# A change to a kernel

A Trainium2 kernel in raw Bass. Each change is traced through the code before it is run; then its result is given, and at the end why.

## The inputs

From the reference program:

~~~python
D_MODEL = 1024
BATCH = 1
SEQ = 512
DEPTH = 2
DEC_BATCH = 1
DEC_SEQ = 1024
PAST_LEN = 128
HEAD_DIM = 64
A_HEADS = 8
A_KV_HEADS = 2
A_GROUP = A_HEADS // A_KV_HEADS
WINDOW = 128
BLOCK = 128
N_BUCKETS = 32
MAX_DIST = 128
B_HEADS = 4
B_NOPE = 64
B_ROPE = 32
B_V = 64
Q_RANK = 192
KV_RANK = 128
ROPE_THETA = 10000.0
Q_BLOCK = 128
C_HEADS = 4
GRID_W = 64
KH_MAX = 8
KW = 16
A_W = A_HEADS * HEAD_DIM
A_KV_W = A_KV_HEADS * HEAD_DIM
B_W = B_HEADS * B_V
C_W = C_HEADS * HEAD_DIM
MIX_W = A_W + B_W + C_W
IN_SIZES = (A_W, A_KV_W, A_KV_W, A_W,
            Q_RANK, KV_RANK, B_ROPE, B_W,
            C_W, C_W, C_W, C_W)
IN_W = sum(IN_SIZES)
DEEPNORM_ALPHA = (2 * DEPTH) ** 0.25
DEEPNORM_BETA = (8 * DEPTH) ** -0.25
LN_EPS = 1e-5
RMS_EPS = 1e-6
NEG = -1e30
kernel_name = 'hybrid_parallel_heads_encoder'
_drawn_inputs = setup_inputs
def setup_inputs(seed: int = 0) -> dict:
    key = jax.random.key(seed)
    ks = jax.random.split(key, 20)
    f32 = jnp.float32
    nrm = lambda k, shape: jax.random.normal(k, shape, dtype=f32)
    col_scale = jnp.concatenate([
        jnp.full((n,), DEEPNORM_BETA if i in (2, 10) else 1.0, dtype=f32)
        for i, n in enumerate(IN_SIZES)])
    return {
        'x_prompt': nrm(ks[0], (BATCH, SEQ, D_MODEL)),
        'x_sample': nrm(ks[1], (DEC_BATCH, DEC_SEQ, D_MODEL)),
        'ln_in_g': 1.0 + 0.02 * nrm(ks[2], (D_MODEL,)),
        'ln_in_b': 0.02 * nrm(ks[3], (D_MODEL,)),
        't5_table': 0.1 * nrm(ks[4], (N_BUCKETS, A_HEADS)),
        'w_in': nrm(ks[5], (DEPTH, D_MODEL, IN_W)) * (D_MODEL ** -0.5) * col_scale,
        'w_uq': nrm(ks[6], (DEPTH, Q_RANK, B_HEADS * (B_NOPE + B_ROPE))) * (Q_RANK ** -0.5),
        'q_norm_g': 1.0 + 0.02 * nrm(ks[7], (DEPTH, Q_RANK)),
        'kv_norm_g': 1.0 + 0.02 * nrm(ks[8], (DEPTH, KV_RANK)),
        'w_uk': nrm(ks[9], (DEPTH, KV_RANK, B_HEADS * B_NOPE)) * (KV_RANK ** -0.5),
        'w_uv': nrm(ks[10], (DEPTH, KV_RANK, B_HEADS * B_V)) * (KV_RANK ** -0.5) * DEEPNORM_BETA,
        'sink': 0.5 * nrm(ks[11], (DEPTH, A_HEADS)),
        'rpb': 0.1 * nrm(ks[12], (DEPTH, C_HEADS, 2 * KH_MAX - 1, 2 * KW - 1)),
        'w_out': nrm(ks[13], (DEPTH, MIX_W, D_MODEL)) * (MIX_W ** -0.5) * DEEPNORM_BETA,
        'ln_g': 1.0 + 0.02 * nrm(ks[14], (DEPTH, D_MODEL)),
        'ln_b': 0.02 * nrm(ks[15], (DEPTH, D_MODEL)),
    }
def setup_inputs(seed=0):
    import zlib
    import numpy as np
    out = dict(_drawn_inputs(seed))
    spreads = {}
    factors = {'ln_in_g': 2.79,
     'ln_in_b': 2.975,
     't5_table': 8.0,
     'w_uq': 7.892,
     'q_norm_g': 8.0,
     'kv_norm_g': 8.0,
     'w_uk': 8.0,
     'w_uv': 6.987,
     'sink': 64.0,
     'rpb': 8.0,
     'w_out': 3.045}
    for name, (base, spread) in spreads.items():
        noise = np.random.default_rng([zlib.crc32(name.encode()), seed]).standard_normal(out[name].shape)
        drawn = base * np.exp(spread * noise) if base else spread * noise
        out[name] = __import__('jax').numpy.asarray(drawn.astype(out[name].dtype))
    for name, factor in factors.items():
        out[name] = (out[name] * factor).astype(out[name].dtype)
    return out
~~~

## The kernel

This version passes the check below. Parts that the changes do not touch are left out, as marked.

~~~python
from contextlib import ExitStack
import numpy as np
import concourse.bass as bass
from concourse import mybir
F32 = mybir.dt.float32
F32R = mybir.dt.float32r
BF16 = mybir.dt.bfloat16
ALU = mybir.AluOpType
ACT = mybir.ActivationFunctionType
AX = mybir.AxisListType
P = 128
DM = 1024
KC = DM // P
DEPTH = 2
SEQ_LEN = (512, 1024)
NTILES = tuple(n // P for n in SEQ_LEN)
TMAX = max(SEQ_LEN)
NTMAX = TMAX // P
ALPHA = (2 * DEPTH) ** 0.25
LN_EPS, RMS_EPS = 1e-5, 1e-6
BIG = 1e30
HD = 64
A_HEADS, A_KV = 8, 2
WINDOW, N_BUCKETS, MAX_DIST = 128, 32, 128
B_HEADS, NOPE, ROPE, Q_RANK, KV_RANK = 4, 64, 32, 192, 128
BD = NOPE + ROPE
C_HEADS, GRID_W, KH, KW = 4, 64, 8, 16
ROPE_THETA = 10000.0
A_SCALE, B_SCALE = HD ** -0.5, BD ** -0.5
WI_AQ, WI_AK, WI_AV, WI_BG = 0, 512, 640, 1632
WI_CQ, WI_CK, WI_CV, WI_CG = 1888, 2144, 2400, 2656
IN_W = 2912
H_AG, H_BG, H_CG, H_AV, H_BT, H_CV = 0, 512, 768, 1024, 1152, 1504
H_W = 1760
BT_KV, BT_KR = Q_RANK, Q_RANK + KV_RANK
UW = 256
IN_UNITS = ("ck", "aq0", "aq1", "ak", "cq", "t0", "t1", "t2", "t3", "t5", "t4", "t6")
UNITS = IN_UNITS + ("o0", "o1", "o2", "o3")
NU = len(UNITS)
TOKEN_UNITS = {
# ... lines 41 to 48 left out
WIN_COL = (0, 8, 24, 32)
WIN_TYPE = (0, 1, 1, 2)
TOEP_OFF = (0, -8, -16)
TOEP_ROWS, TOEP_COLS = 23, 64
class Numbered:
    def __init__(self, keys):
        self.number = {k: i + 1 for i, k in enumerate(keys)}
        self.total = len(self.number)
    def __getitem__(self, key):
        return self.number[key]
class BankUses:
    def __init__(self):
        self.taken, self.freed = [0] * 8, [0] * 8
        self.at = {}
    def take(self, key, bank):
        self.at[key] = (bank, self.taken[bank], self.freed[bank])
        self.taken[bank] += 1
        if key[0] not in ("S", "PT", "fill"):
            self.freed[bank] += 1
    def __getitem__(self, key):
        return self.at[key]
def a_units(s):
    return [("A", qt, kv, t) for t in range(4) for qt in range(NTILES[s]) for kv in range(A_KV)]
def c_units(s):
    return [("C", 2 * hp + h, 4 * rb + b) for rb in range(NTILES[s] // 4) for hp in range(2) for b in range(4)
            for h in range(2)]
def b_units(s):
    return [("B", qt, h) for qt in range(NTILES[s]) for h in range(B_HEADS)]
def units_of(phase, s):
    return {"A": a_units, "C": c_units, "B": b_units}[phase](s)
def key_tiles(u, s):
    if u[0] == "A":
        return min(u[1] + 2, NTILES[s]) - max(u[1] - 1, 0)
    if u[0] == "C":
        return 2 if s == 0 else 3
    return NTILES[s]
def halves_of(u, s):
    n = key_tiles(u, s)
    return [range(c, min(c + 4, n)) for c in range(0, n, 4)]
def feature_order(s, u):
    return [(c, j) for c in range(SEQ_LEN[s] // 512) for j in range(1 if u == "ak" else 2)]
def latent_order(s):
    NT = NTILES[s]
    return [x for t in range(NT + 2) for x in (("latT", t), ("bq", t - 2)) if 0 <= x[1] < NT]
def out_order(s):
    NT = NTILES[s]
    return [(u, t) for u in range(2) for t in range(NT)] + [(u, t) for t in range(NT) for u in (2, 3)]
def pe_steps(ph, s):
    n = len(units_of(ph, s))
    pair = 1 if ph == "B" else 2
    lags = (("S", 0), ("T", 2), ("V", 3)) if ph == "B" else (("S", 0), ("T", 1), ("V", 2))
    steps = [(kind, pair * (j - lag) + k) for j in range(n // pair + lags[-1][1]) for kind, lag in lags
             for k in range(pair) if 0 <= j - lag < n // pair]
    if ph in FILLERS:
        steps.insert(steps.index(("T", 0)), ("fill", 0))
    return steps
LAG_T, LAG_FIN = 2, 5
FILLERS = {"A": 8}
def encoder_kernel(nc, ins, y_out):
    (x_in, ln_in_g, ln_in_b, t5_table, w_in, w_uq, q_norm_g, kv_norm_g, w_uk, w_uv, sink, rpb,
     w_out, ln_g, ln_b, c_ident, c_onehot, c_pen, c_mask, c_cos, c_sin) = ins
    t5row = nc.dram_tensor("t5row", (A_HEADS, 512), F32, kind="Internal").ap()
    rpb_pad = nc.dram_tensor("rpb_pad", (DEPTH, C_HEADS, TOEP_ROWS, TOEP_COLS), F32, kind="Internal").ap()
    rpb_col = nc.dram_tensor("rpb_col", (C_HEADS, 3, 16, TOEP_ROWS, 32), F32, kind="Internal").ap()
    rpb_tile = nc.dram_tensor("rpb_tile", (2, C_HEADS, 3, P, 384), F32, kind="Internal").ap()
    cg_dram = nc.dram_tensor("cg_dram", (TMAX, 256), F32, kind="Internal").ap()
    cv_dram = nc.dram_tensor("cv_dram", (TMAX, 256), F32, kind="Internal").ap()
    ctx = ExitStack()
    def sb(name, shape, dt=F32, stack=None):
        return (stack or ctx).enter_context(nc.sbuf_tensor(name, shape, dt))
    def sem(name):
        return ctx.enter_context(nc.semaphore(name))
    with ctx:
        ident = sb("ident", [P, P])
        hT = sb("hT", [P, NTMAX, H_W])
# ... lines 124 to 184 left out
        psum = ctx.enter_context(nc.psum_tensor("psum", [P, 8, 512], F32))
        bank = [psum[:, b, :] for b in range(8)]
        S_WIDE = [(0, 1), (2, 3)]
        uses = BankUses()
        mm = [0]
        def take_mm(key):
            uses.take(key, mm[0] % 4)
            mm[0] += 1
        for s, NT in enumerate(NTILES):
# ... lines 194 to 204 left out
            for ph in "ACB":
                if ph == "B":
# ... lines 207 to 215 left out
                    for t in range(NT):
                        uses.take(("bqT", s, t), 6 + t % 2)
                U = units_of(ph, s)
                for kind, i in pe_steps(ph, s):
                    if kind == "fill":
                        uses.take(("fill", s, ph), 7)
                    elif kind == "S" and ph == "B" and s == 1:
                        for c in range(2):
                            uses.take(("S", s, U[i], c), S_WIDE[i % 2][c])
                    elif kind == "S":
                        uses.take(("S", s, U[i], 0), i % 4)
                    elif kind == "T":
                        for hf in range(len(halves_of(U[i], s))):
                            uses.take(("PT", s, U[i], hf), 4 + half_no % 2)
                            half_no += 1
                    elif i % 4 == 3:
                        uses.take(("O", s, ph, i // 4), 6 + o_no % 2)
                        o_no += 1
            for t in range(NT):
                for hf in range(2):
                    uses.take(("oT", s, t, hf), 4 + (2 * t + hf) % 4)
            for u, t in out_order(s):
                take_mm(("out", s, u, t))
        def halves(s, ph):
            return [(u, hf) for u in units_of(ph, s) for hf in range(len(halves_of(u, s)))]
# ... lines 241 to 246 left out
        def copied_by_act(s, u, hf):
            return half_index[s, (u, hf)] % 2 == 0
        all_units = [(s, u) for s in range(2) for ph in "ACB" for u in units_of(ph, s)]
        all_groups = [(s, ph, g) for s in range(2) for ph in "ACB" for g in range(len(units_of(ph, s)) // 4)]
        bank_full = [sem(f"bank{b}_full") for b in range(8)]
        bank_free = [sem(f"bank{b}_free") for b in range(8)]
        xin_loaded = [sem(f"xin{i}_loaded") for i in range(NTMAX)]
        w_loaded = [sem(f"w_half{i}_loaded") for i in range(2)]
        w_hi_done = [sem(f"w_half{i}_high") for i in range(2)]
# ... lines 256 to 272 left out
        lnp_loaded, y_stored = sem("lnp_loaded"), sem("y_stored")
        z_loaded = [sem(f"z{i}_loaded") for i in range(NTMAX)]
        ln_stat, ln_sqrt, ln_coef, ln_norm, ln_out = (sem("ln_" + n) for n in ("stat", "sqrt", "coef", "norm", "out"))
        ln_gain, ln_last, pre_gain, pre_gb = sem("ln_gain"), sem("ln_last"), sem("pre_gain"), sem("pre_gb")
        dve_step, pool_step = sem("dve_step"), sem("pool_step")
        layer_done, layer_go = sem("layer_done"), sem("layer_go")
# ... lines 279 to 296 left out
        biasC_no = Numbered([(s, u) for s in range(2) for u in c_units(s)])
        ln_no = Numbered([(s, t) for s in range(2) for t in range(NTILES[s])])
        qtok_no = lat_no = ln_no
        b_hi_no = Numbered([x for s in range(2) for x in [("latT", s, t) for t in range(NTILES[s])] +
                            [("bk", s, h, c) for h in range(B_HEADS) for c in range(SEQ_LEN[s] // 512)] +
                            [("bqT", s, t) for t in range(NTILES[s])]])
        def last_use(s, u):
            if u[0] == "o":
                return ("out", s, int(u[1]), NTILES[s] - 1)
            if u in TOKEN_UNITS:
                return (u, s, NTILES[s] - 1)
            return (u, s, 0 if u == "ak" else 1, SEQ_LEN[s] // 512 - 1)
        def weight_parts(i, hf):
            u, k = UNITS[i], slice(4 * hf, 4 * hf + 4)
            hi, lo = w_hi[:, i % 2, k, :], w_lo[:, i % 2, k, :]
            if u[:2] != "aq":
                w = P if u == "ak" else UW
                return [(w_stage[:, hf, :, 0:w], hi[:, :, 0:w], lo[:, :, 0:w])]
            src = w_stage[:, hf, :, :].rearrange("p k (g h n) -> p k g h n", g=2, h=2)
            hi, lo = (x.rearrange("p k (h g n) -> p k h g n", g=2, h=2) for x in (hi, lo))
            return [(src[:, :, :, j, :], hi[:, :, j, :, :], lo[:, :, j, :, :]) for j in range(2)]
        def split_low(eng, s, i, hf):
            eng.wait_ge(w_hi_done[hf], split_no[s, UNITS[i]])
            for src, hi, lo in weight_parts(i, hf):
                last = eng.tensor_tensor(lo, src, hi.bitcast(F32), ALU.subtract)
            last.then_inc(w_split[hf], 1)
        def wait_full(eng, key):
            b, n, _ = uses[key]
            eng.wait_ge(bank_full[b], n + 1)
            return bank[b]
        def wait_read(eng, key):
            b, _, n = uses[key]
            eng.wait_ge(bank_free[b], n + 1)
        def wait_free(eng, key):
            b, _, n = uses[key]
            if n:
                eng.wait_ge(bank_free[b], n)
            return bank[b]
        def full(key):
            return bank_full[uses[key][0]]
        def free(key):
            return bank_free[uses[key][0]]
        def reversed_keys(ap, k0, n):
            return ap[:, 383 - k0:(383 - k0 - n) if k0 + n < 384 else None:-1]
        def b_scores(s, i):
            return psum[:, 2 * (i % 2):2 * (i % 2) + 2, :] if s else psum[:, i % 4:i % 4 + 1, :]
        def gate_slice(s, ph, g):
            if ph == "B":
                return hT[:, g, H_BG:H_BG + 256].rearrange("p (q k n) -> p q k n", q=2, k=2)
            u = units_of(ph, s)[4 * g]
            if ph == "A":
                _, qt, _, t = u
                return hT[:, qt:qt + 2, H_AG:H_AG + 512].rearrange("p q (k n) -> p q k n", k=2)[:, :, :, 64 * t:64 * t + 64]
            _, h, w = u
            return hT[:, w:w + 2, H_CG + 64 * h:H_CG + 64 * h + 128].rearrange("p q (k n) -> p q k n", k=2)
        x_place = [qA[:, t, :] for t in range(4)] + [qkC[:, 2, :], qkC[:, 3, :], kA[:, :], qA[:, 0, :]]
        pre_bufs = [qA[:, t, :] for t in range(NTILES[0])] + [hT[:, t, 0:DM] for t in range(NTILES[1])]
        block = ctx.enter_context(nc.Block())
        def q_tile(t):
            return slice(t * P, (t + 1) * P)
        def win(ap, s, w):
            rb, b = divmod(w, 4)
            return ap.rearrange("p (r c) -> p r c", c=GRID_W)[:, 8 * rb:8 * rb + 8, 16 * b:16 * b + 16]
# ... lines 360 to 394 left out
        def _(pe):
# ... lines 396 to 399 left out
            def products(key, out, pairs):
                for n, (w, x) in enumerate(pairs):
                    last = nc.tensor.matmul(out, w, x, start=(n == 0), stop=(n == len(pairs) - 1))
                last.then_inc(full(key), 1)
            def transposes(s, kind, t):
                for hf in range(2):
                    key = (kind, s, t, hf)
                    ps = wait_free(pe, key)
                    for j in range(4):
                        c = 4 * hf + j
                        src = x_place[t][:, c * P:(c + 1) * P] if kind == "xT" else hT[:, t, c * P:(c + 1) * P]
                        last = nc.tensor.transpose(ps[:, j * P:(j + 1) * P], src, ident[:, :])
                    last.then_inc(full(key), 1)
            def wait_parts(s, kind, t0):
                for t in (t0 + 2, t0 + 3):
                    for hf in range(2):
                        wait_read(pe, (kind, s, t, hf))
            def in_feature(s, i, u, between=None):
                slot = i % 2
                for n, (c, j) in enumerate(feature_order(s, u)):
                    if between:
                        between(n)
                    wh = w_hi[:, slot, :, j * P:(j + 1) * P]
                    wl = w_lo[:, slot, :, j * P:(j + 1) * P]
                    ps = wait_free(pe, (u, s, j, c))
                    tok = slice(512 * c, 512 * (c + 1))
                    products((u, s, j, c), ps[:, :],
                             [p for k in range(KC) for p in ((wh[:, k], x_hi[:, k, tok]), (wh[:, k], x_lo[:, k, tok]),
                                                             (wl[:, k], x_hi[:, k, tok]))])
            def in_token(s, i, u):
                slot = i % 2
                for t in range(NTILES[s]):
                    ps = wait_free(pe, (u, s, t))
                    xh, xl = x_hi[:, :, q_tile(t)], x_lo[:, :, q_tile(t)]
                    products((u, s, t), ps[:, 0:UW],
                             [p for k in range(KC) for p in ((xh[:, k], w_hi[:, slot, k, :]), (xh[:, k], w_lo[:, slot, k, :]),
                                                             (xl[:, k], w_hi[:, slot, k, :]))])
# ... lines 437 to 467 left out
            def keep_warm(s, ph):
                ps = wait_free(pe, ("fill", s, ph))
                for n in range(FILLERS[ph]):
                    last = nc.tensor.matmul(ps[:, 0:P], ident[:, :], ident[:, :], start=True, stop=True)
                last.then_inc(full(("fill", s, ph)), 1)
            def wait_copied(s, half):
                if copied_by_act(s, *half):
                    pe.wait_ge(pt_act, pt_act_no[s, half])
                else:
                    pe.wait_ge(pt_dve, pt_dve_no[s, half])
            def transpose_probs(s, i, u):
                pe.wait_ge(probs_done, probs_no[s, u])
                src = pB[:, i % 3, :] if u[0] == "B" else pAC[:, i % 3, :]
                for hf, chunks in enumerate(halves_of(u, s)):
                    ps = wait_free(pe, ("PT", s, u, hf))
                    before = half_index[s, (u, hf)] - 2
                    if before >= 0:
                        wait_copied(s, half_list[s][before])
                    for c in chunks:
                        last = nc.tensor.transpose(ps[:, (c % 4) * P:(c % 4 + 1) * P], src[:, c * P:(c + 1) * P], ident[:, :])
                    last.then_inc(full(("PT", s, u, hf)), 1)
            def values(s, i, u):
                okey = ("O", s, u[0], i // 4)
                b = uses[okey][0]
                if i % 4 == 0:
                    wait_free(pe, okey)
# ... lines 494 to 512 left out
                if i % 4 == 3:
                    last.then_inc(bank_full[b], 1)
            with pe.Fori(0, DEPTH) as layer:
                for s, NT in enumerate(NTILES):
                    def x_tiles(tiles):
                        for t in tiles:
                            if s:
                                pe.wait_ge(xin_loaded[t], 16)
                            transposes(s, "xT", t)
                    def rest_of_x(n):
                        if s and n in (1, 2):
                            x_tiles((2 * n + 2, 2 * n + 3))
                        if n % 2 == 0:
                            wait_parts(s, "xT", 2 * n)
# ... lines 527 to 534 left out
                    for ph in "ACB":
                        U = units_of(ph, s)
# ... lines 537 to 570 left out
        def _(act):
            def norm_rows(sems, buf, k):
                act.wait_ge(sems[2], k + 1)
                nc.scalar.activation(buf, buf, ACT.Identity, bias=ln_nm[:, k:k + 1], scale=ln_rs[:, k:k + 1]).then_inc(sems[3], 1)
            def norm_sqrt(sems, k):
                act.wait_ge(sems[0], k + 1)
                nc.scalar.activation(ln_sd[:, k:k + 1], ln_mv[:, k, 1:2], ACT.Sqrt, bias=eps[:, 0:1]).then_inc(sems[1], 1)
            def norm_steps(sems, bufs, k):
                for n, buf in enumerate(bufs):
                    norm_sqrt(sems, k + n)
                    if n:
                        norm_rows(sems, bufs[n - 1], k + n - 1)
            act.wait_ge(pre_mem, 2)
            def store_x(n):
                dst = y_out[0][0, n * P:(n + 1) * P, :] if n < 4 else y_out[1][0, (n - 4) * P:(n - 3) * P, :]
                act.wait_ge(pre_ln[4], n + 1)
                act.dma_start(dst, pre_bufs[n]).then_inc(pre_y, 16)
# ... lines 588 to 599 left out
            def high_part(kind, s, t):
                for hf in range(2):
                    key = (kind, s, t, hf)
                    ps = wait_full(act, key)
                    if kind == "oT" and hf == 1:
                        nc.scalar.activation(x_hi[:, 4:6, q_tile(t)], ps[:, 0:256].rearrange("p (c n) -> p c n", c=2), ACT.Copy)
                        nc.scalar.activation(win(x_hi[:, 6, :], s, t), ps[:, 256:384].rearrange("p (r c) -> p r c", c=16), ACT.Copy)
                        last = nc.scalar.activation(win(x_hi[:, 7, :], s, t), ps[:, 384:512].rearrange("p (r c) -> p r c", c=16), ACT.Copy)
                    else:
                        last = nc.scalar.activation(x_hi[:, 4 * hf:4 * hf + 4, q_tile(t)],
                                                    ps[:, :].rearrange("p (c n) -> p c n", c=4), ACT.Copy)
                    last.then_inc(x_hi_done, 1)
# ... lines 612 to 625 left out
            def pt_copy(s, u):
                for hf, chunks in enumerate(halves_of(u, s)):
                    if copied_by_act(s, u, hf):
                        ps = wait_full(act, ("PT", s, u, hf))
                        n = len(chunks) * P
                        nc.scalar.activation(pt_sb[:, half_index[s, (u, hf)] % 4, 0:n], ps[:, 0:n], ACT.Copy).then_inc(pt_act, 1)
            layer_ln = (ln_stat, ln_sqrt, ln_coef, ln_norm)
            def norm_last_rows(s):
                t, k = NTILES[s] - 1, ln_no[s, NTILES[s] - 1] - 1
                norm_sqrt(layer_ln, k)
                norm_rows(layer_ln, hT[:, t - 1, 0:DM], k - 1)
                norm_rows(layer_ln, hT[:, t, 0:DM], k)
            with act.Fori(0, DEPTH) as layer:
                pieces = [0, 0]
                def split_high(s, i):
                    u = UNITS[i]
                    if i >= 2:
                        wait_full(act, last_use(s, UNITS[i - 2]))
                    elif s:
                        wait_full(act, last_use(0, UNITS[NU - 2 + i]))
                    for hf in range(2):
                        pieces[hf] += weight_pieces(u)
                        act.wait_ge(w_loaded[hf], 16 * pieces[hf])
                        for src, hi, _ in weight_parts(i, hf):
                            last = nc.scalar.activation(hi, src, ACT.Copy)
                        last.then_inc(w_hi_done[hf], 1)
                for s, NT in enumerate(NTILES):
# ... lines 653 to 698 left out
                    for ph in "ACB":
                        U = units_of(ph, s)
# ... lines 701 to 734 left out
                    split_high(s, NU - 1)
                    norm_steps(layer_ln, [hT[:, t, 0:DM] for t in range(NT - 1)], ln_no[s, 0] - 1)
                    if s:
                        norm_last_rows(s)
# ... lines 739 to 741 left out
        def _(dve):
            chain = [0, pre_step]
            def link(ins):
                chain[0] += 1
                ins.then_inc(chain[1], 1)
                dve.wait_ge(chain[1], chain[0])
            def norm_stats(sems, buf, k):
                nc.vector.bn_stats(ln_st[:, k, 0:6], buf[:, 0:512])
                link(nc.vector.bn_stats(ln_st[:, k, 6:12], buf[:, 512:1024]))
                nc.vector.bn_aggr(ln_mv[:, k, :], ln_st[:, k, :]).then_inc(sems[0], 1)
            def norm_coef(sems, k):
                dve.wait_ge(sems[1], k + 1)
                link(nc.vector.reciprocal(ln_rs[:, k:k + 1], ln_sd[:, k:k + 1]))
                nc.vector.tensor_scalar(ln_nm[:, k:k + 1], ln_mv[:, k, 0:1], ln_rs[:, k:k + 1], -1.0,
                                        ALU.mult, ALU.mult).then_inc(sems[2], 1)
            def norm_gain(norm, gain, buf, k):
                dve.wait_ge(norm, k + 1)
                nc.vector.tensor_tensor(buf, buf, qkC[:, 0, :], ALU.mult).then_inc(gain, 1)
            nc.vector.memset(eps[:, 0:1], LN_EPS).then_inc(pre_mem, 1)
            nc.vector.memset(eps[:, 1:2], RMS_EPS).then_inc(pre_mem, 1)
            for n in range(14):
# ... lines 763 to 774 left out
                if n > 1:
                    if n == 2:
                        dve.wait_ge(pre_gb, 16 * 2)
                    norm_gain(pre_ln[3], pre_gain, pre_bufs[n - 2], n - 2)
            chain[:] = [0, dve_step]
            def low_part(kind, s, t):
                for hf in range(2):
                    key = (kind, s, t, hf)
                    dve.wait_ge(x_hi_done, xh_no[kind, s, t, hf])
                    ps = bank[uses[key][0]]
                    if kind == "oT" and hf == 1:
                        parts = [(ps[:, 0:256].rearrange("p (c n) -> p c n", c=2), x_hi[:, 4:6, q_tile(t)], x_lo[:, 4:6, q_tile(t)])]
                        parts += [(ps[:, 256 + 128 * j:384 + 128 * j].rearrange("p (r c) -> p r c", c=16),
                                   win(x_hi[:, 6 + j, :], s, t), win(x_lo[:, 6 + j, :], s, t)) for j in range(2)]
                    else:
                        c = slice(4 * hf, 4 * hf + 4)
                        parts = [(ps.rearrange("p (c n) -> p c n", c=4), x_hi[:, c, q_tile(t)], x_lo[:, c, q_tile(t)])]
                    for whole, hi, lo in parts:
                        last = nc.vector.tensor_tensor(lo, whole, hi.bitcast(F32), ALU.subtract)
                    last.then_inc(free(key), 1)
# ... lines 795 to 819 left out
            def pt_copy(s, u):
                for hf, chunks in enumerate(halves_of(u, s)):
                    if not copied_by_act(s, u, hf):
                        ps = wait_full(dve, ("PT", s, u, hf))
                        n = len(chunks) * P
                        nc.vector.tensor_copy(pt_sb[:, half_index[s, (u, hf)] % 4, 0:n], ps[:, 0:n]).then_inc(pt_dve, 1)
            def group_rinv(s, ph, g):
                u = units_of(ph, s)[4 * g + 3]
                j = unit_index[s, u] - 3
                dve.wait_ge(probs_done, probs_no[s, u])
                nc.vector.reciprocal(rinv[:, j:j + 4], psums[:, j:j + 4]).then_inc(rinv_done, 1)
            def group_out(s, ph, g):
                dve.wait_ge(gate_scaled, group_no[s, ph, g])
                ps = wait_full(dve, ("O", s, ph, g))
                dst = gate_slice(s, ph, g)
                nc.vector.tensor_tensor(dst, ps[:, 0:256].rearrange("p (q k n) -> p q k n", q=2, k=2), dst,
                                        ALU.mult).then_inc(free(("O", s, ph, g)), 1)
            def norm_tail(s):
                k, t = ln_no[s, NTILES[s] - 1] - 1, NTILES[s] - 1
                norm_coef((ln_stat, ln_sqrt, ln_coef), k)
                norm_gain(ln_norm, ln_gain, hT[:, t - 1, 0:DM], k - 1)
                norm_gain(ln_norm, ln_gain, hT[:, t, 0:DM], k)
            with dve.Fori(0, DEPTH) as layer:
                for s, NT in enumerate(NTILES):
                    if s:
                        split_low(dve, s, 0, 1)
                    for t in range(NT):
                        low_part("xT", s, t)
                        if s == 0 and t == 2:
                            split_low(dve, s, 0, 1)
                    if s:
                        norm_tail(0)
                        split_low(dve, s, 1, 1)
                    else:
                        split_low(dve, s, 1, 1)
                        dve.wait_ge(sink_loaded, 16)
                        link(nc.vector.tensor_scalar(nsink[:, :], sink_in[:, :], -1.0, None, ALU.mult))
                    for i, u in enumerate(IN_UNITS):
                        if i:
                            split_low(dve, s, i + 1, 1)
                        if u not in TOKEN_UNITS:
                            continue
# ... lines 862 to 899 left out
                    for ph in "ACB":
                        U = units_of(ph, s)
                        if ph == "A":
                            dve.wait_ge(biasA0_loaded, 16)
                        if ph == "B":
                            for t in range(NT):
                                key = ("latT", s, t)
                                dve.wait_ge(b_hi_done, b_hi_no[key])
                                dve.wait_ge(lat_done, lat_no[s, t])
                                src = bank[uses[key][0]][NOPE:BD, 3 * P:4 * P].unsqueeze(1).broadcast_to([ROPE, 2, P])
                                for k, lo in enumerate(kB_lo):
                                    last = nc.vector.tensor_tensor(lo[NOPE:BD, :, q_tile(t)], src,
                                                                   kB_hi[NOPE:BD, 2 * k:2 * k + 2, q_tile(t)].bitcast(F32), ALU.subtract)
                                last.then_inc(free(key), 1)
                            for h in range(B_HEADS):
                                for c in range(SEQ_LEN[s] // 512):
                                    key = ("bk", s, h, c)
                                    dve.wait_ge(b_hi_done, b_hi_no[key])
                                    tok = slice(512 * c, 512 * (c + 1))
                                    nc.vector.tensor_tensor(kB_lo[h // 2][0:NOPE, h % 2, tok], bank[uses[key][0]][0:NOPE, :],
                                                            kB_hi[0:NOPE, h, tok].bitcast(F32), ALU.subtract).then_inc(free(key), 1)
                            for t in range(NT):
# ... lines 922 to 924 left out
                            for t in range(NT):
                                key = ("bqT", s, t)
                                dve.wait_ge(b_hi_done, b_hi_no[key])
                                nc.vector.tensor_tensor(qB_lo[0:BD, :, q_tile(t)],
                                                        bank[uses[key][0]][0:BD, :].rearrange("p (h n) -> p h n", h=4),
                                                        qB_hi[0:BD, :, q_tile(t)].bitcast(F32), ALU.subtract).then_inc(free(key), 1)
                        for i in range(len(U) + LAG_FIN):
# ... lines 932 to 941 left out
                    for n, t in out_order(s):
                        key = ("out", s, n, t)
                        if t == 0 and n in (1, 2):
                            split_low(dve, s, len(IN_UNITS) + n + 1, 1)
                        if (n, t) == (0, 2):
                            split_low(dve, s, NU - 3, 1)
                        if n == 0:
                            dve.wait_ge(z_loaded[t], 16 * (1 + (s if t < NTILES[0] else 0)))
                        ps = wait_full(dve, key)
                        z = hT[:, t, n * UW:(n + 1) * UW]
                        nc.vector.scalar_tensor_tensor(out=z, in0=z, scalar=ALPHA, in1=ps[:, 0:UW], op0=ALU.mult,
                                                       op1=ALU.add).then_inc(free(key), 1)
                        if n == 3:
                            for m in (2, 3):
                                wait_read(dve, ("out", s, m, t))
                            k = ln_no[s, t] - 1
                            norm_stats((ln_stat, ln_sqrt, ln_coef), hT[:, t, 0:DM], k)
                            if t:
                                norm_coef((ln_stat, ln_sqrt, ln_coef), k - 1)
                            if t > 1:
                                norm_gain(ln_norm, ln_gain, hT[:, t - 2, 0:DM], k - 2)
                    if s:
                        norm_tail(s)
                        dve.wait_ge(ln_gain, ln_no[s, NT - 1])
                        last = hT[:, NT - 1, 0:DM]
                        nc.vector.tensor_tensor(last, last, qkC[:, 1, :], ALU.add).then_inc(ln_last, 1)
                dve.sem_inc(layer_done, 1)
                dve.wait_ge(layer_go, layer + 1)
            totals["dve_step"] = chain[0]
        @block.gpsimd
        def _(pool):
            chain = [0]
            def link(ins):
                chain[0] += 1
                ins.then_inc(pool_step, 1)
                pool.wait_ge(pool_step, chain[0])
            nc.gpsimd.memset(pad_sb[:, :, :], 0.0).then_inc(pre_pool, 1)
            def norm_bias(gain, out_sem, buf, k):
                pool.wait_ge(gain, k + 1)
                nc.gpsimd.tensor_tensor(buf, buf, qkC[:, 1, :], ALU.add).then_inc(out_sem, 1)
            pool.wait_ge(pre_gb, 16 * 2)
            for n in range(12):
                norm_bias(pre_gain, pre_ln[4], pre_bufs[n], n)
            for n in (9, 10, 11):
                pool.wait_ge(pre_ln[4], n + 1)
                pool.dma_start(y_out[1][0, (n - 4) * P:(n - 3) * P, :], pre_bufs[n]).then_inc(pre_y_last, 16)
            with pool.Fori(0, DEPTH) as layer:
                def rotate(x, c, sn, tmp, done):
                    x1, x2 = x
                    a, b, d, e = tmp
                    nc.gpsimd.tensor_tensor(a, x1, c, ALU.mult)
                    nc.gpsimd.tensor_tensor(b, x2, sn, ALU.mult)
                    nc.gpsimd.tensor_tensor(d, x2, c, ALU.mult)
                    link(nc.gpsimd.tensor_tensor(e, x1, sn, ALU.mult))
                    nc.gpsimd.tensor_tensor(x1, a, b, ALU.subtract)
                    nc.gpsimd.tensor_tensor(x2, d, e, ALU.add).then_inc(done, 1)
                def scale_gates(s, ph, g):
                    j = unit_index[s, units_of(ph, s)[4 * g]]
                    pool.wait_ge(rinv_done, group_no[s, ph, g])
                    dst = gate_slice(s, ph, g)
                    nc.gpsimd.tensor_tensor(dst, dst, rinv[:, j:j + 4].rearrange("p (q k) -> p q k", q=2).unsqueeze(3).broadcast_to([P, 2, 2, 64]),
                                            ALU.mult).then_inc(gate_scaled, 1)
                def bias_rows(s, tiles):
                    for t in tiles:
                        norm_bias(ln_gain, ln_out, hT[:, t, 0:DM], ln_no[s, t] - 1)
                for s, NT in enumerate(NTILES):
                    for i in range(len(IN_UNITS)):
                        split_low(pool, s, i, 0)
                        if s and i == 0:
                            bias_rows(0, (NTILES[0] - 2, NTILES[0] - 1))
                    pool.wait_ge(bt_scaled, s + 1)
                    rotate((hT[:, 0:NT, H_BT + BT_KR:H_BT + BT_KR + 16], hT[:, 0:NT, H_BT + BT_KR + 16:H_BT + BT_KR + 32]),
                           cos[:, 0:NT, :], sin[:, 0:NT, :], [rope_k[:, k, 0:NT, :] for k in range(4)], rope_k_done)
                    split_low(pool, s, len(IN_UNITS), 0)
                    for g in range(len(a_units(s)) // 4):
                        scale_gates(s, "A", g)
                    pool.wait_ge(mask_loaded, 16 * (s + 1))
                    pool.wait_ge(cg_loaded, 16 * 8 * sum(NTILES[:s + 1]) // 4)
                    U = c_units(s)
                    for i in range(len(U) + 3):
                        if i < len(U):
                            _, h, w = U[i]
# ... lines 1024 to 1026 left out
                            if i % 8 == 0:
                                pool.wait_ge(toep_loaded[slot], 16 * (rb + 1 + s))
                            if i >= 3:
                                pool.wait_ge(score_done, score_no[s, U[i - 3]])
                            nc.gpsimd.tensor_tensor(biasC[:, i % 3, 0:n], maskC[:, 4 * s + w, 0:n].bitcast(BF16),
                                                    reversed_keys(toep[:, slot, 3 * (h % 2) + WIN_TYPE[b], :], 0, n), ALU.add).then_inc(biasC_done, 1)
                        if i >= 6 and (i - 6) % 4 == 0:
                            scale_gates(s, "C", (i - 6) // 4)
                    for t in range(NT):
                        wait_read(pool, ("bq", s, t))
                        q = qtok[:, t, :].rearrange("p (h n) -> p h n", h=4)
                        c, sn = (a[:, t, :].unsqueeze(1).broadcast_to([P, 4, 16]) for a in (cos, sin))
                        tmp = [rope_q[:, t % 2, k, :].rearrange("p (h n) -> p h n", h=4) for k in range(4)]
                        rotate((q[:, :, NOPE:NOPE + 16], q[:, :, NOPE + 16:BD]), c, sn, tmp, rope_q_done)
                    for g in range(len(b_units(s)) // 4):
                        scale_gates(s, "B", g)
                    for i in range(len(IN_UNITS) + 1, NU):
                        split_low(pool, s, i, 0)
                    pool.wait_ge(lnp_loaded, 32 * (s + 1))
                    bias_rows(s, range(NT - 1 if s else NT - 2))
                pool.sem_inc(layer_done, 1)
                pool.wait_ge(layer_go, layer + 1)
            totals["pool_step"] = chain[0]
        @block.sync
        def _(sp):
            def spread(src, n):
                return bass.AP(src.tensor, src.offset, [[0, P], [1, n]])
            for n in range(12):
                if n == NTILES[0]:
                    sp.dma_start(qkC[:, 0, :], spread(ln_in_g, DM)).then_inc(pre_gb, 16)
                    sp.dma_start(qkC[:, 1, :], spread(ln_in_b, DM)).then_inc(pre_gb, 16)
                src = x_in[0][0, n * P:(n + 1) * P, :] if n < 4 else x_in[1][0, (n - 4) * P:(n - 3) * P, :]
                sp.dma_start(pre_bufs[n], src).then_inc(pre_x[n], 16)
# ... lines 1060 to 1066 left out
            with sp.Fori(0, DEPTH) as layer:
                wi = w_in[layer].rearrange("(k p) n -> p k n", p=P)
                wo = w_out[layer].rearrange("(k p) n -> p k n", p=P)
                def load_unit(s, i, hf):
                    u = UNITS[i]
                    if (s, i) != (0, 0):
                        sp.wait_ge(w_split[hf], split_no[s, u] - 1)
                    k = slice(4 * hf, 4 * hf + 4)
                    if u[:2] == "aq":
                        for kv in range(A_KV):
                            c = WI_AQ + P * int(u[2]) + 256 * kv
                            sp.dma_start(w_stage[:, hf, :, P * kv:P * kv + P], wi[:, k, c:c + P]).then_inc(w_loaded[hf], 16)
                        return
                    if u[0] == "o":
                        src = wo[:, k, UW * int(u[1]):UW * int(u[1]) + UW]
                    elif u == "ak":
                        src = wi[:, k, WI_AK:WI_AK + P]
                    else:
                        c = {"cq": WI_CQ, "ck": WI_CK}.get(u) or TOKEN_UNITS[u][0]
                        src = wi[:, k, c:c + UW]
                    sp.dma_start(w_stage[:, hf, :, 0:src.shape[-1]], src).then_inc(w_loaded[hf], 16)
                def load_x(s, t):
                    sp.dma_start(x_place[t], y_out[s][0, q_tile(t), :]).then_inc(xin_loaded[t], 16)
                def store_y(s, tiles):
                    for t in tiles:
                        sp.wait_ge(*((ln_last, 1) if (s, t) == (1, NTILES[1] - 1) else (ln_out, ln_no[s, t])))
                        sp.dma_start(y_out[s][0, q_tile(t), :], hT[:, t, 0:DM]).then_inc(y_stored, 16)
                sp.dma_start(sink_in[:, :], sink[layer].unsqueeze(0).broadcast_to([P, A_HEADS])).then_inc(sink_loaded, 16)
                def spread_columns(h):
                    for ty in range(3):
                        src = rpb_pad[layer][h].rearrange("r c -> (r c)")
                        src = bass.AP(src.tensor, src.offset + 1 - TOEP_OFF[ty], [[1, 16], [TOEP_COLS, TOEP_ROWS], [1, 32]])
                        sp.dma_start(rpb_col[h, ty], src).then_inc(rpb_spread, 16)
                def spread_rows(h):
                    for rt in range(2):
                        for ty in range(3):
                            base = (h * 3 + ty) * 16 * TOEP_ROWS * 32
                            src = bass.AP(rpb_col.tensor, base + (0, 4)[rt] * 32, [[32, 8], [TOEP_ROWS * 32, 16], [1, 384]])
                            sp.dma_start(rpb_tile[rt, h, ty].rearrange("(r c) n -> r c n", c=16), src).then_inc(rpb_spread, 16)
                for s, NT in enumerate(NTILES):
                    T = SEQ_LEN[s]
                    if s == 0:
                        load_unit(s, 0, 0)
                        load_unit(s, 0, 1)
                    else:
                        wait_full(sp, ("xT", s, 0, 1))
                        load_x(s, NT - 1)
                    for i in range(1, len(IN_UNITS)):
                        load_unit(s, i, 0)
                        load_unit(s, i, 1)
                        if s and i == 1:
                            store_y(0, (NTILES[0] - 2, NTILES[0] - 1))
                        if s == 0 and 1 <= i <= 4:
                            if i == 1:
                                sp.wait_ge(pre_scr, 16 * DEPTH)
                            spread_columns(i - 1)
                        if s == 0 and i == 4:
                            sp.wait_ge(pre_t5, 16)
                            sp.dma_start(biasA0[:, :, :], bass.AP(t5row.tensor, 0, [[1, P], [512 * 4, 2], [1, 384]])
                                         ).then_inc(biasA0_loaded, 16)
                        if s == 0 and 5 <= i <= 8:
                            if i == 5:
                                sp.wait_ge(rpb_spread, 16 * 3 * C_HEADS)
                            spread_rows(i - 5)
# ... lines 1131 to 1145 left out
                    def load_toep(k):
                        h = 2 * (k % 2)
                        sp.dma_start(toep[:, k % 2, :, :], rpb_tile[k // 2, h:h + 2].rearrange("h y p n -> p (h y) n")
                                     ).then_inc(toep_loaded[k % 2], 16)
# ... lines 1150 to 1158 left out
                    G = T // 256
# ... lines 1160 to 1178 left out
                    else:
                        sp.wait_ge(y_stored, 16 * NTILES[0])
                    for t in range(NTMAX - 1 if s == 0 else NTILES[0]):
                        load_x(1 - s, t)
                    sp.dma_start(qkC[:, 0, :], ln_g[layer].unsqueeze(0).broadcast_to([P, DM])).then_inc(lnp_loaded, 16)
                    sp.dma_start(qkC[:, 1, :], ln_b[layer].unsqueeze(0).broadcast_to([P, DM])).then_inc(lnp_loaded, 16)
                    for t in range(NT):
                        wait_full(sp, ("oT", s, t, 1))
                        sp.dma_start(hT[:, t, 0:DM], y_out[s][0, q_tile(t), :]).then_inc(z_loaded[t], 16)
                    for i in (NU - 2, NU - 1):
                        load_unit(s, i, 0)
                        load_unit(s, i, 1)
                    if s == 0:
                        load_unit(1, 0, 0)
                        load_unit(1, 0, 1)
                    store_y(s, range(NT - 2))
                ends = [(bank_full[b], uses.taken[b]) for b in range(8)] + [(bank_free[b], uses.freed[b]) for b in range(8)]
                ends += [(xin_loaded[t], 16 * (2 if t < NTILES[0] else 1)) for t in range(NTMAX)]
                ends += [(w_loaded[hf], 16 * sum(weight_pieces(u) for u in UNITS) * 2) for hf in range(2)]
                ends += [*((x, split_no.total) for x in w_hi_done + w_split), (lat_done, lat_no.total), (b_hi_done, b_hi_no.total), (x_hi_done, xh_no.total), (silu_done, gate_no.total),
                         (bt_ms, 2), (bt_sqrt, 2), (bt_scaled, 2), (rope_k_done, 2), (rope_q_done, qtok_no.total), (sink_loaded, 16),
                         *((x, 32) for x in biasA_loaded), (biasA0_loaded, 16), (mask_loaded, 32), (toep_loaded[0], 48), (toep_loaded[1], 48), (cv_stored, 32),
                         (cg_stored, 32), (cg_loaded, 16 * 24),
                         (vwin_loaded, 16 * 32), (bw_loaded, 16 * 14), (biasC_done, biasC_no.total), (score_done, score_no.total),
                         (probs_done, probs_no.total), (pt_act, pt_act_no.total), (pt_dve, pt_dve_no.total),
                         (rpb_spread, 16 * 9 * C_HEADS), (rinv_done, group_no.total), (gate_scaled, group_no.total), (lnp_loaded, 64)]
                ends += [(z_loaded[t], 16 * (2 if t < NTILES[0] else 1)) for t in range(NTMAX)]
                for x, n in ends:
                    sp.wait_ge(x, n)
                for x, _ in ends:
                    sp.sem_clear(x)
                store_y(1, (NTILES[1] - 2, NTILES[1] - 1))
                last = [(x, ln_no.total) for x in (ln_stat, ln_sqrt, ln_coef, ln_norm, ln_gain)]
                last += [(ln_out, ln_no.total - 1), (ln_last, 1), (pool_step, totals["pool_step"]), (dve_step, totals["dve_step"]),
                         (layer_done, 4)]
                for x, n in last:
                    sp.wait_ge(x, n)
                for x, _ in last:
                    sp.sem_clear(x)
                sp.wait_ge(y_stored, 16 * 12)
                sp.sem_clear(y_stored)
                sp.sem_inc(layer_go, 1)
def weight_pieces(u):
    return 2 if u[:2] == "aq" else 1
def _all(t):
    return t[:, :, :] if len(t.shape) == 3 else t[:, :]
def t5_buckets():
    rel = np.arange(-WINDOW, WINDOW + 1)
    nb = N_BUCKETS // 2
    exact = nb // 2
    n = np.abs(rel)
    nf = np.maximum(n, 1).astype(np.float32)
    large = exact + (np.log(nf / np.float32(exact)) / np.float32(np.log(MAX_DIST / exact)) * np.float32(nb - exact)).astype(np.int32)
    return np.where(rel > 0, nb, 0) + np.where(n < exact, n, np.minimum(large, nb - 1))
def constants():
# ... lines 1234 to 1252 left out
    ang = np.arange(TMAX, dtype=np.float32)[:, None] * freq[None, :]
    tab = [f(ang.astype(np.float64)).astype(np.float32).reshape(NTMAX, P, half).transpose(1, 0, 2).copy() for f in (np.cos, np.sin)]
    return {"c_ident": ident, "c_onehot": onehot, "c_pen": pen, "c_mask": bits, "c_cos": tab[0], "c_sin": tab[1]}
_INS = ["ln_in_g", "ln_in_b", "t5_table", "w_in", "w_uq", "q_norm_g", "kv_norm_g", "w_uk", "w_uv", "sink", "rpb",
        "w_out", "ln_g", "ln_b"]
def kernel(**inputs):
# ... lines 1259 to 1263 left out
    def dram_in(name, a):
        a = np.ascontiguousarray(a)
        arrays[name] = a
        return nc.dram_tensor(name, a.shape, mybir.dt.from_np(a.dtype), kind="ExternalInput").ap()
# ... lines 1268 to 1270 left out
    y_out = [nc.dram_tensor(f"y{s}", (1, n, DM), F32, kind="ExternalOutput").ap() for s, n in enumerate(SEQ_LEN)]
# ... lines 1272 to 1275 left out
~~~

## The check

Each version is built for the chip and then run in the instruction-level simulator with its race detector on. The run must end, and the outputs must be finite and agree with the reference within bounds. A version can fail by a data race, a semaphore race, a deadlock, NaN or inf, wrong values, a read of memory that it has not written, or a refusal by the build. The simulator fills memory that was never written with NaN and refuses most reads of bytes that still belong to an earlier tile.

## Change 1, to the kernel above

~~~diff
--- before.py
+++ after.py
@@ -837,12 +837,10 @@
             def norm_tail(s):
                 k, t = ln_no[s, NTILES[s] - 1] - 1, NTILES[s] - 1
                 norm_coef((ln_stat, ln_sqrt, ln_coef), k)
-                norm_gain(ln_norm, ln_gain, hT[:, t - 1, 0:DM], k - 1)
-                norm_gain(ln_norm, ln_gain, hT[:, t, 0:DM], k)
+                for back in (2, 1, 0):
+                    norm_gain(ln_norm, ln_gain, hT[:, t - back, 0:DM], k - back)
             with dve.Fori(0, DEPTH) as layer:
                 for s, NT in enumerate(NTILES):
-                    if s:
-                        split_low(dve, s, 0, 1)
                     for t in range(NT):
                         low_part("xT", s, t)
                         if s == 0 and t == 2:
@@ -958,7 +956,7 @@
                             norm_stats((ln_stat, ln_sqrt, ln_coef), hT[:, t, 0:DM], k)
                             if t:
                                 norm_coef((ln_stat, ln_sqrt, ln_coef), k - 1)
-                            if t > 1:
+                            if 1 < t < NT - 1:
                                 norm_gain(ln_norm, ln_gain, hT[:, t - 2, 0:DM], k - 2)
                     if s:
                         norm_tail(s)
@@ -1008,7 +1006,8 @@
                     for i in range(len(IN_UNITS)):
                         split_low(pool, s, i, 0)
                         if s and i == 0:
-                            bias_rows(0, (NTILES[0] - 2, NTILES[0] - 1))
+                            split_low(pool, s, 0, 1)
+                            bias_rows(0, range(NTILES[0] - 3, NTILES[0]))
                     pool.wait_ge(bt_scaled, s + 1)
                     rotate((hT[:, 0:NT, H_BT + BT_KR:H_BT + BT_KR + 16], hT[:, 0:NT, H_BT + BT_KR + 16:H_BT + BT_KR + 32]),
                            cos[:, 0:NT, :], sin[:, 0:NT, :], [rope_k[:, k, 0:NT, :] for k in range(4)], rope_k_done)
@@ -1043,7 +1042,7 @@
                     for i in range(len(IN_UNITS) + 1, NU):
                         split_low(pool, s, i, 0)
                     pool.wait_ge(lnp_loaded, 32 * (s + 1))
-                    bias_rows(s, range(NT - 1 if s else NT - 2))
+                    bias_rows(s, range(NT - 1 if s else NT - 3))
                 pool.sem_inc(layer_done, 1)
                 pool.wait_ge(layer_go, layer + 1)
             totals["pool_step"] = chain[0]
@@ -1115,7 +1114,7 @@
                         load_unit(s, i, 0)
                         load_unit(s, i, 1)
                         if s and i == 1:
-                            store_y(0, (NTILES[0] - 2, NTILES[0] - 1))
+                            store_y(0, range(NTILES[0] - 3, NTILES[0]))
                         if s == 0 and 1 <= i <= 4:
                             if i == 1:
                                 sp.wait_ge(pre_scr, 16 * DEPTH)
@@ -1191,9 +1190,8 @@
                     if s == 0:
                         load_unit(1, 0, 0)
                         load_unit(1, 0, 1)
-                    store_y(s, range(NT - 2))
-                ends = [(bank_full[b], uses.taken[b]) for b in range(8)] + [(bank_free[b], uses.freed[b]) for b in range(8)]
-                ends += [(xin_loaded[t], 16 * (2 if t < NTILES[0] else 1)) for t in range(NTMAX)]
+                    store_y(s, range(NT - 3))
+                ends = [(xin_loaded[t], 16 * (2 if t < NTILES[0] else 1)) for t in range(NTMAX)]
                 ends += [(w_loaded[hf], 16 * sum(weight_pieces(u) for u in UNITS) * 2) for hf in range(2)]
                 ends += [*((x, split_no.total) for x in w_hi_done + w_split), (lat_done, lat_no.total), (b_hi_done, b_hi_no.total), (x_hi_done, xh_no.total), (silu_done, gate_no.total),
                          (bt_ms, 2), (bt_sqrt, 2), (bt_scaled, 2), (rope_k_done, 2), (rope_q_done, qtok_no.total), (sink_loaded, 16),
@@ -1203,11 +1201,12 @@
                          (probs_done, probs_no.total), (pt_act, pt_act_no.total), (pt_dve, pt_dve_no.total),
                          (rpb_spread, 16 * 9 * C_HEADS), (rinv_done, group_no.total), (gate_scaled, group_no.total), (lnp_loaded, 64)]
                 ends += [(z_loaded[t], 16 * (2 if t < NTILES[0] else 1)) for t in range(NTMAX)]
-                for x, n in ends:
+                ends += [(bank_full[b], uses.taken[b]) for b in range(8)] + [(bank_free[b], uses.freed[b]) for b in range(8)]
+                for x, n in ends + [(ln_sqrt, ln_no.total)]:
                     sp.wait_ge(x, n)
                 for x, _ in ends:
                     sp.sem_clear(x)
-                store_y(1, (NTILES[1] - 2, NTILES[1] - 1))
+                store_y(1, range(NTILES[1] - 3, NTILES[1]))
                 last = [(x, ln_no.total) for x in (ln_stat, ln_sqrt, ln_coef, ln_norm, ln_gain)]
                 last += [(ln_out, ln_no.total - 1), (ln_last, 1), (pool_step, totals["pool_step"]), (dve_step, totals["dve_step"]),
                          (layer_done, 4)]
~~~

### Trace

**Step 1, the hunks.**
- `norm_tail`: after `norm_coef`, gains for three rows (`t-2`, `t-1`, `t`) instead of two; `hT`, `ln_norm`, `ln_gain`.
- DVE, start of s=1: `split_low(dve, 1, 0, 1)` removed; `w_lo` slot 0, `w_split[1]`.
- Out loop: condition becomes `1 < t < NT - 1`.
- Pool, s=1, i=0: gains `split_low(pool, 1, 0, 1)`; bias rows 1..3 of sequence 0 instead of 2..3.
- Pool end: `bias_rows(0, range(1))` instead of `range(2)`.
- SP, s=1, i=1: stores rows 1..3 of sequence 0.
- SP end: `store_y(s, range(NT - 3))`; bank waits and clears moved to the end of `ends`; an extra wait on `ln_sqrt`; final stores of rows 5..7 of sequence 1.

**Step 2, is every row gained once and in order?** For s=0, NT=4: the loop gains only at t=2 (row 0, k=0). The tail has k=3 and gives k=1, 2, 3. For s=1, NT=8: t=2..6 gives rows 0..4 (k=4..8), and the tail with k=11 gives 9, 10, 11. `ln_gain` therefore counts 1..12 in row order, as `pool.wait_ge(gain, k + 1)` expects. ACT's `norm_steps` over NT-1 bufs normalizes rows 0..NT-3, so row NT-3 needs `ln_norm` = k+1 from there; the other two come from `norm_last_rows`. The tail's first gain waits on nothing new.

**Step 3, bias and store counts.** Pool for s=0 does row 0, then rows 1, 2, 3 in s=1: `ln_out` goes 1, then 2..4. For s=1 it does rows 0..6, giving `ln_out` 5..11, and DVE does row 7 with `ln_last`. The `last` list asks for `ln_no.total - 1` = 11. SP stores s=0 row 0, then 1..3; s=1 rows 0..4, then 5..7. That is 12 stores, matching `sp.wait_ge(y_stored, 16 * 12)`. Each store waits on its own `ln_out` value. Counts close.

**Step 4, the moved split: data.** `split_low(pool, 1, 0, 1)` waits `w_hi_done[1]` for (1, "ck"). ACT raises that in `split_high`, after `wait_full(act, last_use(0, UNITS[14]))` and `w_loaded[1]`. So PE has finished with slot 0 (unit o2) and the staged half has landed before Pool writes `w_lo[:, 0, 4:8]`. The operands are SBUF tensors like those of Pool's hf=0 split; no PSUM operand, which the Trainium skill's PSUM page forbids to this engine.

**Step 5, can two engines' increments of `w_split[1]` change places?** Before ck, DVE's increment for (0, o3) comes from `split_low(dve, 0, 15, 1)`. `load_unit(1, 0, 1)` waits `w_split[1] >= split_no - 1`, which includes that increment, and Pool's split follows that load through ACT. After ck, DVE's `split_low(dve, 1, 1, 1)` needs `w_hi_done[1]` for aq0. ACT sets it only after `load_unit(1, 1, 1)` has landed, and that load waits for Pool's ck increment. The chain is strictly serial on both sides, so no wait is met by a different increment.

**Step 6, does the new placement make a cycle?** Pool reaches the ck split after `bias_rows(0, range(1))`, whose gain DVE gives at t=2 of the s=0 out loop, and after `lnp_loaded`. The split itself waits only on ACT. PE can then run ck and, at n=1 and n=2, transpose x tiles 4..7; DVE runs its eight `low_part` calls and enters `norm_tail(0)`. Pool's rows 1..3 wait on that tail, but both ck halves are already split. SP's `load_unit(1, 1, 1)` waits only for the split, and its store of rows 1..3 follows the bias rows. SP at the end of s=0 waits only for `ln_out` 1. ACT's place for `norm_last_rows(0)` is left out, but its inputs (DVE `ln_stat` and tail coefficients) come as before. No cycle appears.

**Step 7, PE's wait on `w_split`.** Those lines (527 to 534) are left out. Nothing printed shows PE relying on DVE order for the second half; whether it names `w_split[1]` is not guessed at.

**Step 8, longer life of row 1.** `hT[:, 1, 0:1024]` and `qkC[:, 0:2]` are now read in s=1. Rows 2 and 3 were already read there by the same engines and after row 1 in their order, so a guard that covers `ln_out` 4 or `y_stored` 64 covers row 1 also. The DMA page says that when DMAs in flight together share a semaphore, a partial count does not tell which have landed; the printed `sp.wait_ge(y_stored, 16 * NTILES[0])` waits for the full count of the stores issued by then. The guard on token-unit writes to `hT` is left out.

**Step 9, the clears, the most delicate place.** In the out loop at n=3, DVE runs `wait_read(dve, ("out", s, m, t))` on `bank_free`. SP waits on the same final `bank_free` values and then clears. If SP clears before DVE's t=7 wait, DVE hangs or races. In the earlier code `store_y(1, range(6))` closed this: row 5's gain stood after the t=7 wait. Now the last store before the clears is row 4, gained at t=6, which does not close it. Does anything else? The wait loop runs over `ends + [(ln_sqrt, ln_no.total)]`. `ln_sqrt` = 12 comes from ACT's `norm_sqrt` of k=11, which waits `ln_stat` 12. That is incremented by `bn_aggr` in `norm_stats`, after DVE's t=7 `wait_read`. All waits precede all clears, so the clear is ordered.

**Step 10, other waits against those clears.** Pool's `lnp_loaded` 64 wait precedes its s=1 bias rows; SP waits `ln_out` 9 first, which closes it. ACT's last `w_loaded` and `bank_full` waits precede its `norm_steps`, so `ln_sqrt` 12 covers them. DVE's `z_loaded` and `bank_full` waits precede `ln_stat` 12. `ln_sqrt` itself is not in `ends`, so DVE's tail `norm_coef` still finds 12; it is cleared only after `ln_gain` 12. Moving the bank entries later in the list alters no required value.

**Step 11, the weighing.** Rows, counts, split order and clears all close. The riskiest access is SP's clear of `bank_free` against DVE's last `wait_read`, closed by `ends + [(ln_sqrt, ln_no.total)]`. What remains open is the left-out guards on `hT` and PE's left-out wait. The forecast is a pass.

Verdict before the run: it passes the check (chance of passing: 86 in 100).

### Result

The version passed the check.

## Why change 1 passed

A near version failed with a semaphore race:

~~~text
SemaphoreRace: SP (I-12967) clears semaphore 109:bank1_free from 49 to 0 and is not ordered after DVE (I-11397)'s wait for it >= 49, which this update can make false again: on hardware the wait may pass before that, after it, or never.
~~~

From that version to this one (the hunks that bear on the fault; 6 others are left out):

~~~diff
--- before.py
+++ after.py
@@ -1204,5 +1203,5 @@
                 ends += [(z_loaded[t], 16 * (2 if t < NTILES[0] else 1)) for t in range(NTMAX)]
                 ends += [(bank_full[b], uses.taken[b]) for b in range(8)] + [(bank_free[b], uses.freed[b]) for b in range(8)]
-                for x, n in ends:
+                for x, n in ends + [(ln_sqrt, ln_no.total)]:
                     sp.wait_ge(x, n)
                 for x, _ in ends:
~~~

The place most easily broken is SP's clearing of `bank_free` at the end of a layer. DVE's out loop at t=7, n=3 runs `wait_read(dve, ("out", s, m, t))`, a wait on `bank_free` at its last value; SP waits for the same value and then clears. Both waits passing on one value gives no order between DVE's wait and the clear.

The near version kept `for x, n in ends:`. Its store lines are among the hunks left out; if it too stored only rows 0..4 of sequence 1 before the clears, the last of them, row 4, is gained at t=6, before the t=7 waits, so nothing tied the clear to them. Its message says so: SP clears `bank1_free` from 49 to 0, "not ordered after DVE (I-11397)'s wait for it >= 49". That the wait is the t=7 `wait_read` is likely; the message gives only the instruction id.

This version waits in `ends + [(ln_sqrt, ln_no.total)]`. `ln_sqrt` reaches 12 through ACT's `norm_sqrt`, which waits `ln_stat` 12, raised by `bn_aggr` after those waits in DVE's order. All waits come before any clear. The deciding rule, that a clear must be ordered after every wait it could make false again, comes from the message.

The trace in hindsight. The forecast was right. Step 9 decided it, and it named both the hazard and the closing wait. Its remark that row 5's gain closed the clear in the earlier code also recounts: with `range(NT - 2)`, row 5 was gained at t=7 after the `wait_read`.

The counts in steps 2 and 3 recount to 12 gains, 11 `ln_out` and 12 stores. One sentence of step 3 is false: "Each store waits on its own `ln_out` value" does not hold for row 7 of sequence 1, whose store waits on `ln_last` in `store_y`. The verdict does not rest on it.

Step 7 (PE's wait on `w_split`) and step 8 (guards on `hT` writes) rested on left-out lines, as did ACT's place for `norm_last_rows(0)` in step 6. The pass settles these for the simulator only; a chip was not run.

To carry over. When a change shortens the work that a clearing engine waits for, check that some remaining wait is raised after every other engine's last wait on each cleared semaphore; reaching the same final value does not order the clear.
